# A change to a kernel

A Trainium2 kernel in raw Bass. Each change is traced through the code before it is run; then its result is given, and at the end why.

## The inputs

From the reference program:

~~~python
D_MODEL = 2048
BATCH = 1
SEQ = 512
DEPTH = 1
DEC_BATCH = 8
DEC_SEQ = 1
PAST_LEN = 2048
PAGE_SIZE = 128
D_ATT = D_MODEL // 2
D_LRU = D_MODEL - D_ATT
HEAD_DIM = 128
N_ATT_HEADS = D_ATT // HEAD_DIM
N_LRU_BLOCKS = 8
LRU_BLOCK = D_LRU // N_LRU_BLOCKS
CONV_W = 4
LRU_C = 8.0
D_FF = 4 * D_MODEL
Q_BLOCK = 128
D_IN_COLS = 3 * D_ATT + N_ATT_HEADS + 2 * D_LRU
EPS = 1e-6
NEG_INF = -1e30
kernel_name = 'hymba_rglru_fox_decode_step'
~~~

The reference program's inputs, by name, type and shape:

~~~text
x_prompt: float32 [1, 512, 2048]
x_sample: float32 [8, 1, 2048]
cache_k: float32 [1, 160, 128, 8, 128]
cache_v: float32 [1, 160, 128, 8, 128]
cache_logf: float32 [1, 160, 128, 8]
state_conv: float32 [1, 8, 3, 1024]
state_h: float32 [1, 8, 1024]
page_table: int32 [8, 16]
g_mix: float32 [1, 2048]
w_in: float32 [1, 2048, 5128]
b_f: float32 [1, 8]
w_conv: float32 [1, 4, 1024]
b_conv: float32 [1, 1024]
w_gate_a: float32 [1, 8, 128, 128]
b_gate_a: float32 [1, 1024]
w_gate_x: float32 [1, 8, 128, 128]
b_gate_x: float32 [1, 1024]
lru_lambda: float32 [1, 1024]
g_att_out: float32 [1, 1024]
g_lru_out: float32 [1, 1024]
w_out: float32 [1, 2048, 2048]
g_ffn: float32 [1, 2048]
w_up: float32 [1, 2048, 8192]
w_down: float32 [1, 8192, 2048]
g_final: float32 [2048]
~~~

## The kernel

This version passes the check below. Parts that the changes do not touch are left out, as marked.

~~~python
from contextlib import ExitStack
import concourse.bass as bass
from concourse import mybir
F32 = mybir.dt.float32
F32R = mybir.dt.float32r
I32 = mybir.dt.int32
U32 = mybir.dt.uint32
ALU = mybir.AluOpType
ACT = mybir.ActivationFunctionType
AX = mybir.AxisListType
P = 128
EPS = 1e-6
NEG = -1e30
LRU_C = 8.0
def hymba_step(nc, x_prompt, x_sample, cache_k, cache_v, cache_logf, state_conv, state_h, page_table,
# ... lines 16 to 33 left out
    CH = 8
# ... lines 35 to 63 left out
    R_CONV, R_BCONV = 0, CW * NL
    R_BA, R_BX, R_LAM = R_BCONV + NL, R_BCONV + 2 * NL, R_BCONV + 3 * NL
# ... lines 66 to 70 left out
    with ExitStack() as ctx:
# ... lines 72 to 75 left out
        PS = ctx.enter_context(nc.psum_tensor("PS", [P, 8, 512], F32))
# ... lines 77 to 81 left out
        A = sb("A", [P, KD, T])
# ... lines 83 to 246 left out
        sig_done, decay_done, ratio_ready, root_done, lru_done = (
            sem("sig_done"), sem("decay_done"), sem("ratio_ready"), sem("root_done"), sem("lru_done"))
        m8_ready, shifted, pp_ready, pvs_ready = (
            sem("m8_ready"), sem("shifted"), sem("pp_ready"), sem("pvs_ready"))
        mt_ps, md_ready, max_ps = sem("mt_ps"), sem("md_ready"), sem("max_ps")
# ... lines 252 to 344 left out
        MT_PS, MAX_PS = PS[0:NH, 6, P:2 * P], PS[:, 6, 2 * P:2 * P + NH]
# ... lines 346 to 354 left out
        def _(sp):
# ... lines 356 to 368 left out
            rows = [(w_conv[0], R_CONV), (b_conv, R_BCONV), (b_gate_a, R_BA), (b_gate_x, R_BX), (lru_lambda, R_LAM),
# ... lines 370 to 372 left out
            for j in range(TT):
                sp.dma_start(XT[:, j, :], x_prompt[0, j * P:(j + 1) * P, :]).then_inc(x_in[j], 16)
                for src, r in rows[4 * j:4 * j + 4]:
# ... lines 376 to 412 left out
            def out_cols(u):
                rows = slice(NH, KD) if u < CH else slice(0, NH)
                c = P * out_tile(u % CH, 0)
                return w_out_v[:, rows, c:c + 2 * P]
            def step(i, head, prev, nxt, older=True):
# ... lines 418 to 420 left out
                ahead = 4 if head else 2
                for q in range(4):
# ... lines 423 to 426 left out
                    if head:
# ... lines 428 to 433 left out
                    if head and q == 1:
# ... lines 435 to 442 left out
                if not head:
# ... lines 444 to 642 left out
        def _(act):
# ... lines 644 to 820 left out
            def step(i, head, prev, older=True, final=False):
                def broadcast_query():
                    if head:
# ... lines 824 to 828 left out
                def next_hi():
                    if head:
# ... lines 831 to 836 left out
                if head:
# ... lines 838 to 843 left out
                if head:
# ... lines 845 to 858 left out
                if head:
# ... lines 860 to 863 left out
                if head:
# ... lines 865 to 1111 left out
        def _(dve):
# ... lines 1113 to 1325 left out
            def maximum(h, rows=MT_PS):
                dve.wait_ge(mt_ps, h + 1)
                V.tensor_reduce(MR[:, :], rows, AX.X, ALU.max)
# ... lines 1329 to 1336 left out
            def step(i, head, prev, first=False, final=False):
                h = i - 1
                if head:
# ... lines 1340 to 1352 left out
                if head:
                    dve.wait_ge(qb_ready, i + 1)
                    score(i, range(0, 2))
                if head:
# ... lines 1357 to 1360 left out
                elif head:
# ... lines 1362 to 1365 left out
                if head:
# ... lines 1367 to 1371 left out
                if head:
                    score(i, range(6, 8))
                if head:
# ... lines 1375 to 1379 left out
                if head:
                    score(i, range(10, 12))
                if head:
# ... lines 1383 to 1391 left out
                if head and not final:
# ... lines 1393 to 1610 left out
            def add_rows(c, d, m, pair=None):
                pair = (2 if d % 2 == 0 else 0) + m if pair is None else pair
                dve.wait_ge(down_done, KD * c + 2 * d + m + 1)
                rows = A[:, 2 * d + m, :].rearrange("p (a t) -> p a t", a=2)
                V.tensor_tensor(rows, rows, pair_view(pair), ALU.add).then_inc(d_out[pair // 2], 1)
# ... lines 1616 to 1774 left out
        def _(pe):
# ... lines 1776 to 1976 left out
            def transpose_probs(h):
                pe.wait_ge(p_norm, h + 1)
                for j in range(TT):
                    bank, c = PT_BANK[j]
                    for t in range(j, TT):
                        ins = tr(PS[:, bank, c + (t - j) * P:c + (t - j + 1) * P],
                                 PR[:, P_AT[t] + j * P:P_AT[t] + (j + 1) * P], ident[:, :])
                    if j != 2:
                        ins.then_inc(pt_ps, 1)
            def attend(h):
                pe.wait_ge(vtok_ready, h + 1)
                for j in range(TT):
                    pe.wait_ge(pt_ready, 3 * h + min(j + 1, 3))
                    ins = mm(PS[:, 4, j * P:SEQ], vtok[:, j, :], PT[:, PT_AT[j]:PT_AT[j] + (TT - j) * P],
                             start=j == 0, stop=j == TT - 1)
                ins.then_inc(att_ps, 1)
            def last_states():
                hr = (CW - 1) * NL * (NB + 1) // 2
                cv = CVALL[:, :, :].rearrange("p r n -> p (r n)")
                pe.wait_ge(lru_done, NL)
                pe.wait_ge(pt_ready, 3 * NH)
                tr(PS[0:NL * (NB + 1), 5, 0:P], HALL[:, :, :].rearrange("p r n -> p (r n)"), ident[:, :])
                for g in range(2):
                    ins = tr(PS[0:hr, 5, (g + 1) * P:(g + 2) * P], cv[:, g * hr:(g + 1) * hr], ident[:, :])
                ins.then_inc(tail_h, 1)
            def merge_sums():
                pe.wait_ge(merge_in, 1)
                pe.wait_ge(att_ready, NH)
                new_s = PS[:, 4, 0:NH * NB]
                mm(new_s, ones[:, :], qcur[:, 0:64], start=True, stop=False)
                mm(new_s, ones[0:NB, :], qcur[0:NB, 64:128], start=False, stop=True)
                mm(PS[:, 6, 0:NH * NB], ones[:, :], DEN[:, :, :].rearrange("p h b -> p (h b)"), start=True, stop=True)\
                    .then_inc(merge_ps, 1)
            def lru_sums():
                pe.wait_ge(merge_in, 2)
                pe.wait_ge(tail_rows, 1)
                pe.wait_ge(nsq_used, NH + 1)
                norm_sums(SSL, 4)
            def att_sums():
                pe.wait_ge(nsq_used, 2 * NH + 1)
                pe.wait_ge(sample_ss, 1)
                pe.wait_ge(pvs_ready, NB)
                norm_sums(SSA, 6)
            def sample_rows():
                pe.wait_ge(ms_read, 2)
                for src, b0 in ((KS, 4), (VS, 6)):
                    for h in range(NH):
                        ins = tr(PS[0:NB, b0 + h // 4, (h % 4) * P:(h % 4 + 1) * P], src[:, h, :], ident[:, :])
                ins.then_inc(tail_t, 1)
            def max_rows(i, dst=MT_PS):
                pe.wait_ge(m8_ready, i)
                tr(dst, M8[:, :], ident[:, :]).then_inc(mt_ps, 1)
            def max_all(i, dst=MAX_PS):
                pe.wait_ge(md_ready, i)
                mm(dst, ones[0:NH, :], MD[:, :], start=True, stop=True).then_inc(max_ps, 1)
            def step(i, head, prev, older=True, final=False):
                def queries():
                    if not prev:
                        slot, w = at(U_L - 1, 0)
                        pe.wait_ge(tile_out[slot], w + 1)
                        pe.wait_ge(cum_ready, 6)
                        for n in range(NH):
                            ins = mm(PS[:, 4 + n // 4, n % 4 * P:(n % 4 + 1) * P], A[:, n, SEQ:SEQ + 1].to_broadcast([P, P]), ident[:, :],
                                     start=True, stop=True)
                        ins.then_inc(qb_ps, 1)
                        return
                    if isinstance(i, int) and i == 1:
                        pe.wait_ge(cum_ready, 9)
                    pe.wait_ge(qcol_ready, i)
                    pe.wait_ge(sig_done, i)
                    for n in range(2):
                        ins = mm(PS[:, 4 + n, :], SELQ[:, n:n + 1].to_broadcast([P, P]), QROW[:, 0:SEQ], start=True, stop=True)
                    ins.then_inc(qb_ps, 1)
                def head_scores():
                    if head:
                        pe.wait_ge(qb_ready, i + 1)
                    pe.wait_ge(shifted, i)
                    scores(i - 1)
                    if older:
                        value_cols(i - 2)
                def rows():
                    pe.wait_ge(tile_out[at(U_L, 0)[0]], at(U_L, 2 * i)[1] + 1)
                    if prev:
                        pe.wait_ge(pt_ready, 3 * i)
                    for j in range(TT):
                        ins = tr(PS[:, 5, j * P:(j + 1) * P], kT[:, j * P:(j + 1) * P], ident[:, :])
                    ins.then_inc(ktr_ps, 1)
                    pe.wait_ge(tile_out[at(U_L + 1, 0)[0]], at(U_L + 1, 2 * i)[1] + 1)
# ... lines 2065 to 2084 stand in the diff
                        f.append(lambda: values(i - 2, OLDER_AT[q, n], NVS))
                    if (q, n) in extra:
                        f.append(extra[q, n])
                    return f
                for q in range(4):
                    insert = {n: places(q, n) for n in range(2 * KD)}
                    if final and q == 3:
                        unit(U_L + q, 2 * i, U_L + q, 2 * i, insert, kts=range(NH, KD), last=False).then_inc(xn_passed, 1)
                        for f in insert[KD - 1]:
                            f()
                        unit(U_L + q, 2 * i, U_L + q, 2 * i, {n - KD: f for n, f in insert.items() if n >= KD},
                             kts=range(0, NH), first=False)
                    else:
                        unit(U_L + q, 2 * i, U_L + q, 2 * i, insert)
                if head:
                    pe.wait_ge(gw_full, 32 * (i + 1))
                    pe.wait_ge(conv_done, i + 1)
                    if prev:
                        pe.wait_ge(att_ready, i)
                    pe.wait_ge(ktok_ready, i + 1)
                    pe.wait_ge(vtok_ready, i + 1)
                    for g, sl in GATE_PARTS:
                        ins = mm(GATE_ROWS[:, g * T + sl.start:g * T + sl.stop], GW[:, g, :], XC[:, sl], start=True, stop=True,
                                 skip_group_check=True)
                    ins.then_inc(gates_ps, 1)
            pe.wait_ge(cum_ready, 3)
            step(0, True, False)
            step(1, True, True, False)
            with pe.Fori(2, NH - 1) as i:
                step(i, True, True)
            step(NH - 1, True, True, final=True)
            h, last_b = NH - 1, NB - 1
            slot, w = at(U_O, 0)
            pe.wait_ge(lo_done, 2 * w + slot + 1)
            for k in range(NH, KD):
                for m in range(2):
                    out_products(0, m, [k], ready={0: (xl_ready, 2 * KD + k - NH + 1)})
                if k == NH + 4:
                    values(last_b - 1, 12, 2)
                if k == KD - 2:
                    values(last_b - 1, 14, 2)
            def head_scores():
                pe.wait_ge(shifted, NB)
                scores(h, last=True)
                value_cols(last_b - 1)
            out_unit(1, {14: [lambda: max_rows(NB, MT_LAST)], 20: [lambda: max_all(NB, MAX_LAST)], 24: [head_scores]})
            out_unit(2, {7: [lambda: values(last_b, 0, NVS)], 9: [lambda: transpose_probs(h)], 19: [lambda: attend(h)]})
            out_unit(3, {9: [lambda: values(last_b, 4, NVS)]})
            out_unit(4, {3: [lambda: values(last_b, 8, NVS)], 13: [last_states], 25: [merge_sums], 29: [lambda: values(last_b, 12, NVS)]})
            out_unit(5, {9: [lambda: value_cols(last_b)], 17: [lru_sums]})
            out_unit(6, {7: [att_sums]})
            out_unit(7, {13: [sample_rows]})
            pe.wait_ge(xl_ready, 3 * KD)
            pe.wait_ge(sample_lo, 1)
            for u in range(CH, 2 * CH):
                out_unit(u)
            def residual_sums():
                pe.wait_ge(acc_used, KD + 2)
                pe.wait_ge(ms_read, 2)
                for c in range(2):
                    ins = mm(PS[:, 4 + c, 0:HT], ones[:, :], ACC[:, c * HT:(c + 1) * HT], start=True, stop=True)
                ins.then_inc(ss_done, 1)
            for n in range(CF):
                if n == 0:
                    unit(U_F, 0, T_F, 0, {21: [residual_sums]}, kts=OUT_ORDER, ready={a: (xl_ready, 3 * KD + a + 1) for a in range(KD)})
                else:
                    unit(U_F + n, 0, T_F + n, 0)
            FIRST, SECOND = slice(0, HT), slice(HT, T)
            OPERAND = ((XH[:, 0:KB, FIRST], XL[:, 0:KB, FIRST]), (TH[0], TL[0]), (TH[1], TL[1]),
                       (XH[:, KB:KD, FIRST], XL[:, KB:KD, FIRST]), (XH[:, 0:KB, SECOND], XL[:, 0:KB, SECOND]),
                       (XH[:, KB:KD, SECOND], XL[:, KB:KD, SECOND]), (TH[2], TL[2]))
            BANK = (0, 1, 2, 0, 2, 1, 2)
            def up_pair(c, j):
                n = pair_count(c, j)
                for q in range(PROD):
                    i = PROD * j + q
                    xh, xl = OPERAND[q]
                    wh, wl = RING_H[SLOT[i]], RING_L[SLOT[i]]
                    pe.wait_ge(f_lo, op_count(c, i) + 1)
                    if isinstance(c, int) and c == 1 and j == 0 and q == 0:
# ... lines 2165 to 2191 left out
            def down_tile(c, d, m, pair, kts, rows={}):
                i = UPS + d
                wh, wl = RING_H[SLOT[i]], RING_L[SLOT[i]]
                return products(HH, HL, lambda k: wh[:, (2 * k + m) * P:(2 * k + m + 1) * P], lambda k: wl[:, (2 * k + m) * P:(2 * k + m + 1) * P],
                                [PS[:, 2 * pair + c2, 0:HT] for c2 in range(2)], kts, insert=rows, first=kts[0] == 0, last=kts[-1] == CF - 1)
# ... lines 2197 to 2332 left out
    B, S, D = a['x_prompt'].shape
# ... lines 2334 to 2345 left out
~~~

## The check

Each version is built for the chip and then run in the instruction-level simulator with its race detector on. The run must end, and the outputs must be finite and agree with the reference within bounds. A version can fail by a data race, a semaphore race, a deadlock, NaN or inf, wrong values, a read of memory that it has not written, or a refusal by the build. The simulator fills memory that was never written with NaN and refuses most reads of bytes that still belong to an earlier tile.

## Change 1, to the kernel above

~~~diff
--- before.py
+++ after.py
@@ -2065,20 +2065,29 @@
                     for j in range(TT):
                         ins = tr(PS[:, 6, j * P:(j + 1) * P], vT[:, j * P:(j + 1) * P], ident[:, :])
                     ins.then_inc(vtr_ps, 1)
+                def maximum_and_queries():
+                    max_rows(i)
+                    if head:
+                        queries()
+                def attend_and_rows():
+                    attend(i - 1)
+                    if head:
+                        rows()
                 extra = {}
                 if head:
                     if not prev:
                         extra[1, 5] = other_rows
-                    extra[0, 13 if prev else 5] = queries
-                    extra[3, 7] = rows
+                        extra[0, 5] = queries
+                        extra[3, 7] = rows
                 if prev:
-                    extra[0, 15] = lambda: max_rows(i)
+                    extra[0, 15] = maximum_and_queries
                     extra[0, 21] = lambda: max_all(i)
                     extra[1, 5] = head_scores
-                    extra[2, 15] = lambda: transpose_probs(i - 1)
-                    extra[2, 27] = lambda: attend(i - 1)
+                    extra[2, 27] = attend_and_rows
                 def places(q, n):
                     f = []
+                    if prev and (q, n) == (2, 21):
+                        f.append(lambda: transpose_probs(i - 1))
                     if prev and (q, n) in VALUES_AT:
                         f.append(lambda: values(i - 1, VALUES_AT[q, n], NVS))
                     if prev and older and (q, n) in OLDER_AT:
~~~

### Trace

1. The diff, in order.
 - New `maximum_and_queries`: `max_rows(i)` and then `queries()`. It touches bank 6 through `MT_PS`, banks 4 and 5, and semaphores `m8_ready`, `mt_ps`, `qcol_ready`, `sig_done`, `qb_ps`, and at i = 1 `cum_ready`.
 - New `attend_and_rows`: `attend(i - 1)` and then `rows()`. It touches bank 4, then banks 5 and 6, with `att_ps`, `ktr_ps`, `vtr_ps`.
 - With `prev` false, `queries` stays at (0,5) and `rows` at (3,7). With `prev` true, `queries` moves from (0,13) to (0,15), behind `max_rows`, and `rows` moves from (3,7) to (2,27).
 - `transpose_probs(i - 1)` moves from (2,15) to (2,21), through `places`, ahead of any `values` at that place.
 - No buffer, shape or other engine's program changes.

2. Are all calls still issued exactly once? Step 0 has head true and prev false: `other_rows` at (1,5), `queries` at (0,5), `rows` at (3,7), as before. Steps 1 to 7 have prev true. Keys (0,15), (0,21), (1,5), (2,27) are distinct, and (2,21) is appended directly. `range(2 * KD)` is 0 to 31 with KD = 16, so 21 and 27 are reached. The split unit under `final and q == 3` concerns q = 3 only, and its places 0..15 and 16..31 are still both served. Each increment count per step is therefore unchanged: `mt_ps` 1, `qb_ps` 1, `ktr_ps` 1, `vtr_ps` 1, `att_ps` 1, and `pt_ps` 3 (j = 0, 1, 3).

3. Closures: `attend_and_rows` calls `attend` and the `rows` of the same `step` scope, and `rows` is defined above it. In `places`, the lambda captures `i`, which `step` does not rebind. Inside `pe.Fori` the register value i is only used as in the old lambdas, and `isinstance(i, int) and i == 1` remains inside `queries`. For i = 1 that adds a wait on `cum_ready` 9, now after the maximum transpose. Nothing here is evaluated differently at build time.

4. Does the swap at (0,15) create a cycle? `max_rows(i)` waits `m8_ready >= i`; at i = 1 that is 1, at i = 4 it is 4, at i = 7 it is 7. These are the maxima for sample i - 1, whose scores were begun in step i - 1. Before, `queries` was issued first, so Vector could have obtained `qb_ready` i + 1 before making M8. Now M8 has to be made without it. Vector's printed order has `dve.wait_ge(qb_ready, i + 1)` and `score(i, range(0, 2))` after lines 1340 to 1352. The increment of `m8_ready` is not printed: it lies either at the end of step i - 1, in those lines, or later. Only a placement behind the `qb_ready` wait would form the cycle. `h = i - 1` is set at the top of the step, which fits work on the previous head coming early, but the deciding line is left out and no printed line closes the cycle outright.

5. The reverse direction: could making M8 or `maximum` come first on Vector be harmed? `maximum(h)` waits `mt_ps >= h + 1`, which is i. The tensor engine now supplies this before asking for `qcol_ready` and `sig_done`. If `maximum` precedes the query wait on Vector, the new order supplies it sooner. No printed wait of `queries` is passed over by `max_rows`.

6. Memory at (0,15). `tr(dst, M8)` writes bank 6, columns 128 to 255, rows 0 to 7. The queries write PS banks 4 and 5, all 512 columns each. Vector may read `MT_PS` in bank 6 while the tensor engine writes banks 4 and 5. The Trainium skill's PSUM page makes a collision a matter of one bank and quadrant, so different banks are safe. Before the change, the transpose in bank 6 ran after the queries were issued, while their reader could be in banks 4 and 5; these are again different banks.

7. Was bank 6 free for `max_rows` without the query waits before it? Its previous content in step i - 1 is the vT rows. The end of step i - 1 has `pe.wait_ge(vtok_ready, i + 1)` with that step's i, so vtok for it is copied out before step i begins. The semaphore is already past that point, and the queries' waits are not needed for this bank.

8. Banks 4 and 5 for `queries`: bank 4 held attention of the earlier head, closed by `pe.wait_ge(att_ready, i)` at the previous step's end when prev. Bank 5 held kT rows, closed by `ktok_ready`. The gates' use is guarded by `sig_done >= i`, still inside `queries`. `head_scores` at (1,5) keeps its `qb_ready` i + 1 wait, so the scores follow the evacuation of the queries. `max_all` at (0,21) writes bank 6, columns 256 to 263, after `md_ready`. That order is unchanged.

9. `transpose_probs` later at (2,21). It waits `p_norm >= i`; the later spot cannot weaken that wait. Does anything between (2,15) and (2,21) need its result? `attend` at (2,27) is the printed consumer, through `pt_ready` 3(i-1)+1, +2, +3. For i = 1 that is 1, 2, 3, 3 over j = 0 to 3. Three `pt_ps` increments come before it at (2,21). `values` may fall in places 16 to 20, and its waits are left out, so a wait on an engine that first sits on `pt_ps` cannot be excluded from the print.

10. `rows` at (2,27), first wait: `tile_out` for U_L, 2i, the unit of q = 0. The second `tile_out` wait is for U_L + 1, 2i, the unit of q = 1. Both units have issued all their products before q = 2 starts, so this is no wait on q = 2's own output. Could their evacuation sit behind something issued only after (2,27), such as q = 3 products? Scalar and Vector evacuations are left out. An evacuation of q = 1 held behind the end of q = 2 would be a strange order, but the printed lines do not show it.

11. Bank 5 and 6 overwrite at (2,27). `attend(i - 1)` ends with `pt_ready >= 3(i-1)+3 = 3i`, and `rows` has `pt_ready >= 3 * i`. At i = 1 both are 3, at i = 7 both are 21. The probability copies have left PSUM before the rows go in. The reads of `MT_PS` and `MAX_PS` precede the normalisation that `p_norm` reports, through the `shifted` wait in `head_scores` ahead of the scores. The score reads precede it by data dependence.

12. `attend` writes bank 4, and its reader may start upon `att_ps` while `rows` writes banks 5 and 6. Those are different banks, so no collision. No open accumulation group is hit: `attend` ends with `stop` at j = 3, and the unit products stand in separate banks as far as the plan shows.

13. The SBUF side of `rows`. Its increment lets a reader overwrite vtok with head i. `attend(i - 1)` reads vtok[j], and it is issued before the transposes that raise `vtr_ps`. The TensorE page states that matmuls complete in program order, so `vtr_ps` implies that the attention products have finished. This closes the most dangerous new adjacency. For ktok, its reader waits and earlier uses are on unseen engines; their own waits must guard it, since the old gap between (2,27) and (3,7) carried no printed semaphore.

14. kT and vT as sources: written by the q = 0 and q = 1 evacuations, which both `tile_out` waits cover. Shapes, transposes and engines stay as they were.

15. Weighing. Counts and bank hand-offs agree in the first, middle and last trips. The remaining risks are cycles through left-out lines, chiefly M8 behind the query wait on Vector, and secondarily `values` behind the probability copies. The riskiest new access is `rows` into banks 5 and 6 straight behind `attend`, closed by `pe.wait_ge(pt_ready, 3 * i)`, with vtok closed by in-order matmul completion. The forecast is a pass, with deadlock the likeliest failure.

Verdict before the run: it passes the check (chance of passing: 72 in 100).

### Result

The version failed with a data race.

~~~text
PsumBankConflict: PSUM bank conflict (core 0): PE WRITE(PS) and the earlier Activation READ(PS) both use PSUM bank 6, partitions 0-31, and nothing orders them: the earlier instruction is Activation instruction #95 and engine PE is only synchronized with Activation instructions through #91.
Prior Instruction I-2821 : ACT Activation out=[dt.float32@PR_set+520:[[1280, 128], [1, 520]]] in=[dt.float32@PS_set+2820:[[4096, 128], [1, 520]], dt.float32@PRM_set+48:[[128, 128], [1, 1]], 1, 0] func=ActivationFunctionType.Sigmoid  update:S[sig_done]++1
Current Instruction I-7404 :  PE Matmult wait:S[m8_ready]>=1 out=[dt.float32@PS_set+3200:[[4096, 8], [1, 128]]] in=[dt.float32@ident_r_set:[[128, 128], [1, 128]], dt.float32@M8_set:[[8, 128], [1, 8]]] start_tensor_calc=True stop_tensor_calc=True is_transpose=True tile_size=(128, 32) tile_position=(0, 0)  update:S[mt_ps]++1
~~~

## Trying a fix

The tensor engine's transpose of M8 starts at element 3200 of PS, which is bank 6, column 128. The earlier Activation sigmoid reads 520 elements from 2820, hence through 3339: bank 5 from column 260 and bank 6 up to column 267. It increments `sig_done`. Step 0 ends with the matmuls into `GATE_ROWS`; step 1 then reaches `max_rows(1)`, which waits only on `m8_ready`. Formerly `queries` at (0,13) waited on `sig_done` first. In `maximum_and_queries`, the line `max_rows(i)` now stands before that wait. A repair can supply `sig_done >= i` before the transpose. One wait ahead of `max_rows(i)` keeps the new order; inside `max_rows` it would also alter the tail's call with `MT_LAST`. The `rows` calls still follow `queries`, so they need no such wait.

~~~diff
--- before.py
+++ after.py
@@ -2067,4 +2067,5 @@
                     ins.then_inc(vtr_ps, 1)
                 def maximum_and_queries():
+                    pe.wait_ge(sig_done, i)
                     max_rows(i)
                     if head:
~~~

The wait orders the sigmoid's read before the bank 6 write in every step with `prev`. It adds no cycle by itself, since `queries` formerly placed the same wait before `max_rows`, and no count changes. What remains is the swapped order: `max_rows` still precedes the `qcol_ready` and `cum_ready` waits, which may guard another reader through left-out lines, and the earlier `rows` has not been exercised. A pass is more likely than another fault. Chance of passing: 77 in 100.

The patched version passed the check.

The pass confirms that waiting for the Sigmoid's increment suffices. It cures the fault and keeps `max_rows(i)` ahead of `queries()`, but PE now waits on `sig_done` before the transpose. The text before the patch says "The `rows` calls still follow `queries`, so they need no such wait". That reason holds only in steps with `prev`: in step 0 `queries` returns before its `sig_done` wait, and that `rows` is safe because no gate products precede it. The patched version was not run on a chip.

## Why change 1 failed

The deciding rule is in the message and in the Trainium skill's page "PSUM — Partial Sum Buffer": accesses of two engines to one bank and quadrant have to be ordered. Before the change, the `sig_done` wait inside `queries` at (0, 13) protected `max_rows` at (0, 15).

A chip is exposed too: an overlap raises `PSUM_COLLISION`, and the columns themselves coincide, so an early transpose would replace unread gate values. Whether timing produces the overlap was not run.

The trace in hindsight. Step 7 failed: "Its previous content in step i - 1 is the vT rows" and "the queries' waits are not needed for this bank". After the `vtok_ready` wait, the same step still issues `GATE_ROWS[:, g * T + sl.start:g * T + sl.stop]`. `A[:, n, SEQ:SEQ + 1]` shows T above 512, so two gates need more than 1024 columns and must touch three banks. Step 8 named the gates but only under banks 4 and 5 and never carried their third bank to `MT_PS`. Step 15 repeats the error with "Counts and bank hand-offs agree in the first, middle and last trips".

Step 5 is false as well: "No printed wait of `queries` is passed over by `max_rows`". With `prev` true all of those on that path are, `sig_done` included. Step 6 compared the queries' banks 4 and 5, and not the earlier Sigmoid read.

The cycle feared in step 4 does not exist: the patched version keeps `max_rows(i)` before `queries()` and ran to its end. The suspicions of steps 9 and 10 about `transpose_probs` and `rows` concern placements that it also keeps, and they did not come true.

To carry over. When a PE write is moved ahead of a block containing waits, list each of those waits and ask which PSUM banks its signaller may still be reading or writing, sizing multi-bank results such as two gates of T columns in full.
